# A change to a kernel

A Trainium2 kernel in Tile. Each change is traced through the code before it is run; then its result is given, and at the end why.

## The inputs

From the reference program:

~~~python
D_MODEL = 2048
BATCH = 1
SEQ = 512
DEPTH = 1
ATTN_WIDTH = D_MODEL // 2
ATTN_HEAD_DIM = 128
ATTN_HEADS = ATTN_WIDTH // ATTN_HEAD_DIM
DILATED_BRANCHES = ((128, 1), (512, 4), (2048, 16))
ROPE_THETA = 500000.0
ROPE_DIM = ATTN_HEAD_DIM // 4
HG_WIDTH = D_MODEL - ATTN_WIDTH
HG_EXPAND = 128
HG_HEADS = HG_WIDTH // HG_EXPAND
HG_CHUNK = 64
MIX_WIDTH = ATTN_WIDTH + HG_WIDTH
IN_COLS = 3 * ATTN_WIDTH + 4 * HG_WIDTH
D_FF = 4 * D_MODEL
N_MOD = 6
EPS = 1e-6
kernel_name = 'hybrid_dilated_attn_hgrn2_block'
_drawn_inputs = setup_inputs
def setup_inputs(seed: int = 0) -> dict:
    key = jax.random.key(seed)
    ks = jax.random.split(key, 20)
    f32 = jnp.float32
    nrm = lambda k, shape, scale: jax.random.normal(k, shape, f32) * scale
    gain = lambda k, shape: 1.0 + 0.05 * jax.random.normal(k, shape, f32)
    x = jax.random.normal(ks[0], (BATCH, SEQ, D_MODEL), f32)
    c = jax.random.normal(ks[1], (BATCH, D_MODEL), f32)
    positions = (jnp.arange(SEQ, dtype=jnp.int32)[None, :]
                 + jax.random.randint(ks[2], (BATCH, 1), 0, 4096, dtype=jnp.int32))
    return {
        'x': x,
        'c': c,
        'positions': positions,
        'norm1_w': gain(ks[3], (DEPTH, D_MODEL)),
        'w_ada': nrm(ks[4], (DEPTH, D_MODEL, N_MOD * D_MODEL), 0.5 * D_MODEL ** -0.5),
        'b_ada': nrm(ks[5], (DEPTH, N_MOD * D_MODEL), 0.02),
        'w_in': nrm(ks[6], (DEPTH, D_MODEL, IN_COLS), D_MODEL ** -0.5),
        'q_norm_w': gain(ks[7], (DEPTH, ATTN_HEAD_DIM)),
        'k_norm_w': gain(ks[8], (DEPTH, ATTN_HEAD_DIM)),
        'attn_out_norm_w': gain(ks[9], (DEPTH, ATTN_WIDTH)),
        'hg_lb_logits': nrm(ks[10], (DEPTH + 1, HG_WIDTH), 0.5),
        'hg_norm_w': gain(ks[11], (DEPTH, HG_EXPAND)),
        'w_out': nrm(ks[12], (DEPTH, MIX_WIDTH, D_MODEL), MIX_WIDTH ** -0.5),
        'norm2_w': gain(ks[13], (DEPTH, D_MODEL)),
        'w_ff1': nrm(ks[14], (DEPTH, D_MODEL, D_FF), D_MODEL ** -0.5),
        'w_ff2': nrm(ks[15], (DEPTH, D_FF, D_MODEL), D_FF ** -0.5),
    }
def setup_inputs(seed=0):
    import zlib
    import numpy as np
    out = dict(_drawn_inputs(seed))
    spreads = {}
    factors = {'norm1_w': 4.863,
     'q_norm_w': 8.0,
     'k_norm_w': 8.0,
     'attn_out_norm_w': 31.162,
     'hg_lb_logits': 7.483,
     'hg_norm_w': 7.366,
     'norm2_w': 8.0}
    for name, (base, spread) in spreads.items():
        noise = np.random.default_rng([zlib.crc32(name.encode()), seed]).standard_normal(out[name].shape)
        drawn = base * np.exp(spread * noise) if base else spread * noise
        out[name] = __import__('jax').numpy.asarray(drawn.astype(out[name].dtype))
    for name, factor in factors.items():
        out[name] = (out[name] * factor).astype(out[name].dtype)
    return out
~~~

## The kernel

This version passes the check below. Parts that the changes do not touch are left out, as marked.

~~~python
from contextlib import ExitStack
import concourse.bass as bass
import concourse.tile as tile
from concourse import mybir
from concourse._compat import with_exitstack
from concourse.masks import make_identity
F32 = mybir.dt.float32
F32R = mybir.dt.float32r
I32 = mybir.dt.int32
AF = mybir.ActivationFunctionType
ALU = mybir.AluOpType
AX = mybir.AxisListType
P = 128
D = 2048
S = 512
NK = D // P
NT = S // P
AH = 8
HH = 8
DH = 128
FF = 4 * D
EPS = 1e-6
MAGIC = 12582912.0
# ... lines 24 to 27 left out
NLEV = 6
QS = float(DH) ** -0.5
def _split(nc, pool, src, n=512, eng=None, scale=None):
    hi = pool.tile([P, 512], F32R, name="whi", tag="whi")[:, 0:n]
    lo = pool.tile([P, 512], F32R, name="wlo", tag="wlo")[:, 0:n]
    if scale is None:
        nc.scalar.copy(hi, src)
        _split.low = (eng or nc.vector).tensor_tensor(lo, src, hi.bitcast(F32), op=ALU.subtract)
    else:
        nc.scalar.activation(hi, src, AF.Copy, scale=scale)
        _split.low = nc.vector.scalar_tensor_tensor(lo, src, scale, hi.bitcast(F32), op0=ALU.mult, op1=ALU.subtract)
    return hi, lo
@with_exitstack
def hybrid_block(ctx, tc, x, c, positions, norm1_w, w_ada, b_ada, w_in, q_norm_w, k_norm_w,
# ... lines 42 to 48 left out
    win_v = w_in[0].rearrange("(k p) n -> p k n", p=P)
# ... lines 50 to 52 left out
    const = ctx.enter_context(tc.tile_pool(name="const", bufs=1))
    pw = ctx.enter_context(ExitStack())
    wr = pw.enter_context(tc.tile_pool(name="wr", bufs=4))
    pa = ctx.enter_context(ExitStack())
    ca = pa.enter_context(tc.tile_pool(name="ca", bufs=1))
    dr = ctx.enter_context(tc.tile_pool(name="dr", bufs=1, space=bass.MemoryType.DRAM))
    ps = ctx.enter_context(tc.tile_pool(name="ps", bufs=4, space=bass.MemoryType.PSUM))
    def bank(name, tag="bg"):
        return ps.tile([P, 512], F32, name=name, tag=tag)
    ident = const.tile([P, P], F32, name="ident")
    make_identity(nc, ident)
    mhalf = const.tile([P, 32], F32, name="mhalf")
    pool.memset(mhalf, -0.5)
    sc = const.tile([P, NK], F32, name="sc")
    dve.memset(sc, 0.0)
    act.activation(sc, sc, AF.Sigmoid)
    crow = ca.tile([P, P], F32, name="crow", tag="rows")
# ... lines 70 to 74 left out
    n1c = const.tile([P, NK], F32, name="n1c")
    dve.tensor_copy(n1c, ps_c[:, NK:2 * NK])
    bcol = const.tile([P, 96], F32, name="bcol")
# ... lines 78 to 80 left out
    rows = ca.tile([P, P], F32, name="rows", tag="rows")
    pool.memset(rows, 0.0)
    posi = ca.tile([NT, P], I32, name="posi")
# ... lines 84 to 88 left out
    cols = const.tile([P, 48], F32, name="cols")
    n2c, aoc, hgc, posc = cols[:, 0:16], cols[:, 16:24], cols[:, 40:41], cols[:, 44:48]
    rw = ca.tile([P, 2, 32], F32, name="rw")
    wcol = ca.tile([P, 2], F32, name="wcol")
# ... lines 93 to 96 left out
    lnc_sb = ca.tile([P, 512], F32, name="lnc_sb")
    pool.dma_start(lnc_sb, lnc)
    hgm = ca.tile([P, NLEV, 32], F32, name="hgm")
    pool.dma_start(hgm, hgmask.rearrange("p (l t) -> p l t", t=32))
    ifq = ca.tile([P, 16], F32, name="ifq")
    pool.dma_start(ifq, inv_freq.broadcast_to([P, 16]))
    asked, marks = [None], []
    def gemv(view, vec, col0, n=512, early=False):
        accs = [(work("acc") if early else gv.tile([P, 512], F32, name="acc"))[:, 0:n] for _ in range(2)]
        nk = 512 // n
        for k0 in range(0, NK, nk):
            raw = slot("araw") if early else gv.tile([P, 512], F32, name="araw", bufs=4)
# ... lines 109 to 120 left out
    def run_all(g):
        for _ in g:
            pass
        return gemv.acc
    def to_cols(accs, dst):
        nb = accs[0].shape[1] // P
        parts = 1 if nb == 4 else 2
        if parts == 1:
            dve.tensor_tensor(accs[0], accs[0], accs[1], op=ALU.add)
        yield
        pc = bank("pc")
        for j in range(nb):
            for u in range(parts):
                c = (j * parts + u) * P
                pe.transpose(pc[:, c:c + P], accs[u][:, j * P:(j + 1) * P], ident)
        for j in range(nb):
            c = pc[:, j * parts * P:(j + 1) * parts * P]
            act.activation(c, c, AF.Copy, accum_out=dst[:, j:j + 1])
    g1c = const.tile([P, NK], F32, name="g1c")
    s1c = const.tile([P, NK], F32, name="s1c")
    g2c = const.tile([P, NK], F32, name="g2c")
    s2c = const.tile([P, NK], F32, name="s2c")
    gcol = const.tile([P, NK], F32, name="gcol")
    def mod_cols(kind, b, dst, nw, n=512, early=False):
        for _ in gemv(ada_v, sc, kind * D + b * n, n, early):
            yield
        nb = n // P
        d = dst[:, b * nb:(b + 1) * nb]
        yield from to_cols(gemv.acc, d)
        dve.tensor_tensor(d, d, bcol[:, kind * NK + b * nb:kind * NK + (b + 1) * nb], op=ALU.add)
        if nw is not None:
            mod_cols.last = dve.scalar_tensor_tensor(d, d, 1.0, nw[:, b * nb:(b + 1) * nb], op0=ALU.add, op1=ALU.mult)
        yield
    def mod_rows(kind, dst, lag=3):
        col = gcol
        for b in range(4):
            yield from mod_cols(kind, b, col, None)
        for _ in range(lag):
            yield
        pr = bank("pr")
        pe.transpose(pr[0:NK, 0:P], col, ident)
        row = work("row")
        act.copy(row[0:NK, 0:P], pr[0:NK, 0:P])
        nc.sync.dma_start(dst.rearrange("o (r p) -> (o r) p", p=P), row[0:NK, 0:P])
        yield
    evacuated = []
    def load_w(view, k0, c0, n=512, eng=None, ahead=True, raws=None, behind=False, cast_behind=False, gain=None):
        with tc.high_priority() if ahead else ExitStack():
            raw = wr.tile([P, 2, n], F32, name="wraw", tag="raw", bufs=4)
            with tc.issue_after(marks[-3].ins) if behind else ExitStack():
                nc.sync.dma_start(raw, view[:, k0:k0 + 2, c0:c0 + n])
            if raws is not None:
                raws[:] = [raw[:, 0], raw[:, 1]]
            with tc.issue_after(evacuated[0].ins) if cast_behind and evacuated else ExitStack():
                return [_split(nc, wr, raw[:, j], n, eng if j else None, None if gain is None else gain[:, k0 + j:k0 + j + 1])
                        for j in range(2)]
    def tok_mm(banks, hi, lo, whi, wlo, first, last):
        for ti in range(NT):
            ts = slice(ti * P, (ti + 1) * P)
            pe.matmul(banks[ti], lhsT=hi[:, ts], rhs=whi, start=first, stop=False)
            pe.matmul(banks[ti], lhsT=hi[:, ts], rhs=wlo, start=False, stop=False)
            pe.matmul(banks[ti], lhsT=lo[:, ts], rhs=whi, start=False, stop=last)
    def ch_mm(banks, hi, lo, whi, wlo, first, last):
        for j in range(len(banks)):
            js = slice(j * P, (j + 1) * P)
            pe.matmul(banks[j], lhsT=whi[:, js], rhs=hi, start=first, stop=False)
            pe.matmul(banks[j], lhsT=whi[:, js], rhs=lo, start=False, stop=False)
            pe.matmul(banks[j], lhsT=wlo[:, js], rhs=hi, start=False, stop=last)
    def rstd_of(dst, ss, n, inv_n):
        dve.tensor_scalar(dst, ss, inv_n, EPS, op0=ALU.mult, op1=ALU.add)
        pool.tensor_tensor(dst, dst, mhalf[:, 0:n], op=ALU.pow)
    io = pa.enter_context(tc.tile_pool(name="io", bufs=30))
    pk = ctx.enter_context(ExitStack())
    gv = pk.enter_context(tc.tile_pool(name="gv", bufs=2))
    wk = pk.enter_context(tc.tile_pool(name="wk", bufs=8))
    atp = pk.enter_context(tc.tile_pool(name="atp", bufs=1))
    sm = pk.enter_context(tc.tile_pool(name="sm", bufs=4))
    edge = ctx.enter_context(tc.tile_pool(name="edge", bufs=1, side="right"))
    edge.tile([P, 24], F32, name="edge_pad")
    ph1 = ctx.enter_context(ExitStack())
    ph0 = ctx.enter_context(ExitStack())
    hp1 = ph1.enter_context(tc.tile_pool(name="hp1", bufs=1, side="right"))
    hp0 = ph0.enter_context(tc.tile_pool(name="hp0", bufs=1, side="right"))
    def slot(name, dt=F32):
        return io.tile([P, 512], dt, name=name, tag="io")
    def work(name, dt=F32):
        return wk.tile([P, 512], dt, name=name, tag="wk")
    def pair(i):
        return [(hp0, hp1)[i % 2].tile([P, S], F32R, name=f"{c}{i}", tag=f"{c}{i}") for c in ("hi", "lo")]
    def split_to(hl, src):
        act.copy(hl[0], src)
        dve.tensor_tensor(hl[1], src, hl[0].bitcast(F32), op=ALU.subtract)
# ... lines 213 to 215 left out
    def first_groups(c_f, c_q, before, after):
        bt = [bank("prj", tag="mm") for _ in range(4)]
        bc = [bank("prc") for _ in range(2)]
        for k0 in range(0, NK, 2):
            before(k0)
            wt = load_w(win_v, k0, c_f, ahead=False, gain=g1c)
            wc = load_w(win_v, k0, c_q, 256, None, ahead=False, gain=g1c)
            for j in range(2):
                k = k0 + j
                ch_mm(bt, hhi[k], hlo[k], *wt[j], k == 0, k == NK - 1)
                ch_mm(bc, hhi[k], hlo[k], *wc[j], k == 0, k == NK - 1)
            after(k0)
        return bt, bc
    shift_done, behind = set(), []
    def shift_gen(b):
        yield from mod_cols(0, b, s1c, None, 512, True)
        shift_done.add(b)
    def shift_block(k0):
        behind.extend((k0, k0 + 1))
        for _ in range(8):
            bg_step()
        while k0 == NK - 2 and len(shift_done) < 4:
            bg_step()
        for k in [k for k in behind if k // 4 in shift_done]:
            shifted(k)
            behind.remove(k)
    def shifted(k):
        for d in (hhi[k], xnT[k]):
            act.activation(d, xnT[k], AF.Identity, scale=g1c[:, k:k + 1], bias=s1c[:, k:k + 1])
        dve.tensor_tensor(hlo[k], xnT[k], hhi[k].bitcast(F32), op=ALU.subtract)
    bgw = []
    def bg_step():
        while bgw:
            try:
                return next(bgw[0])
            except StopIteration:
                bgw.pop(0)
    tasks = []
    def tick(n=1):
        for _ in range(n):
            while tasks:
                try:
                    next(tasks[0])
                    break
                except StopIteration:
                    tasks.pop(0)
    owed = [0.0]
    def project(c0, mm, rate=1.85, after=None):
        banks = [bank("prj", tag="mm") for _ in range(4)]
        for k0 in range(0, NK, 2):
# ... lines 266 to 280 left out
    def split_mix():
        if len(mixp) == NK or mix[korder[len(mixp)]] is None:
            return False
        mixp.append(pair(len(mixp)))
        split_to(mixp[-1], mix[korder[len(mixp) - 1]])
        return True
    def split_early(k):
        if k >= 8 and len(mixp) < k - 1:
            split_mix()
    def evac(banks, name):
        ts = []
        for ti in range(NT):
            t = slot(name)
            with tc.high_priority():
                evacuated[:] = [act.copy(t, banks[ti])]
            ts.append(t)
        return ts
    def qk_norm(ts, i, rs):
        for ti in range(NT):
            jk = wk.tile([P, 512], F32, name="jk", tag="ev", bufs=2)
# ... lines 301 to 305 left out
            r = sm.tile([P, 4, 4, 16], F32, name="rot", bufs=2)
# ... lines 307 to 322 left out
    def qk(c0, name, i):
        ts = evac(project(c0, tok_mm), name)
        rs = sm.tile([P, NT, 4], F32, name=f"rs{i}", bufs=2)
        bgw.insert(0, qk_norm(ts, i, rs))
        return ts if i else (ts, rs)
    def attention(qr, ks, vs):
        qs, rsq = qr
        place = {3: (0, 0), 2: (1, 0), 0: (1, 384), 1: (2, 0)}
        def heads_t(h):
            tT = []
            for i, src in enumerate((qs, ks)):
                pt = bank("ptq")
                for ti in range(NT):
                    pe.transpose(pt[:, ti * P:(ti + 1) * P], src[ti][:, h * DH:(h + 1) * DH], ident)
                t = work("qT")
                act.activation(t, pt, AF.Copy, scale=wcol[:, i:i + 1])
                tT.append(t)
            return tT
        def scores(h, qT, kT):
            lsum = sm.tile([P, NT], F32, name="lsum")
            m = sm.tile([P, NT], F32, name="m")
# ... lines 344 to 373 left out
        def values(h, p_sb, lsum):
            hs = slice(h * DH, (h + 1) * DH)
            po = bank("po")
            for ti in range(NT):
                b, o = place[ti]
                for sj in range(ti + 1):
                    pe.matmul(po[:, ti * P:(ti + 1) * P], lhsT=p_sb[b][:, o + sj * P:o + (sj + 1) * P],
                              rhs=vs[sj][:, hs], start=sj == 0, stop=sj == ti)
            dve.reciprocal(lsum, lsum)
            for ti in range(NT):
                dve.tensor_scalar(qs[ti][:, hs], po[:, ti * P:(ti + 1) * P], lsum[:, ti:ti + 1], None, op0=ALU.mult)
# ... lines 385 to 400 left out
    def attention_norm(aos):
        ssa = sm.tile([P, NT, 2], F32, name="ssa", bufs=1)
        ra = sm.tile([P, NT], F32, name="ra", bufs=1)
        for ti in range(NT):
            for u in range(2):
                jk = wk.tile([P, 512], F32, name="jk", tag="ev", bufs=2)
                act.activation(jk, aos[u][ti], AF.Square, accum_out=ssa[:, ti, u:u + 1])
        dve.tensor_reduce(ra, ssa, axis=AX.X, op=ALU.add)
# ... lines 409 to 413 left out
    def attention_out(aos):
        for u in range(2):
            for h in range(4):
                to_mix(u * 4 + h, aos[u], slice(h * DH, (h + 1) * DH), aoc[:, u * 4 + h:u * 4 + h + 1])
                yield
    def to_mix(k, src, hs, wcol):
        pt = bank("ptm")
        for ti in range(NT):
            pe.transpose(pt[:, ti * P:(ti + 1) * P], src[ti][:, hs], ident)
        mix[k] = slot("mix")
        act.activation(mix[k], pt, AF.Identity, scale=wcol)
    at_bufs = []
    def forget(hd, src, f, bias=0.0):
        act.activation(f, src, AF.Sigmoid, bias=bias)
        dve.tensor_scalar(f, f, omlb[:, hd:hd + 1], lb[:, hd:hd + 1], op0=ALU.mult, op1=ALU.add)
    def hgrn_q(ht):
# ... lines 430 to 436 left out
        for q in qs:
            sg = wk.tile([P, 512], F32, name="sg", tag="ev", bufs=2)
# ... lines 439 to 442 left out
    def blocks32(dst, lhs, rhs):
        for b in range(16):
            r0 = (b % 4) * 32
            bs = slice(b * 32, b * 32 + 32)
            pe.matmul(dst[r0:r0 + 32, (b // 4) * 32:(b // 4) * 32 + 32], lhsT=lhs[:, bs], rhs=rhs[:, bs],
                      start=True, stop=True)
    def hgrn_head(h, f, q, vs, ss, lead):
        hs = slice(h * DH, (h + 1) * DH)
        AT = at_bufs[h % 2]
        far_sb = atp.tile([P, 6, P], F32, name="far_sb")
# ... lines 453 to 455 left out
        near = sm.tile([P, 4, 32], F32, name="near", bufs=2)
        def level(L):
            with tc.high_priority(offset=400):
                return level_ops(L)
# ... lines 460 to 476 left out
        def masked(src, l0, nl):
            mt = work("mt")[:, 0:nl * P].rearrange("p (l b t) -> p l b t", l=nl, t=32)
            for l in range(nl):
                dve.tensor_tensor(mt[:, l], src[:, l], hgm[:, l0 + l:l0 + l + 1].broadcast_to([P, 4, 32]), op=ALU.mult)
            if nl == 4:
                dve.tensor_tensor(mt[:, 0:2], mt[:, 0:2], mt[:, 2:4], op=ALU.add)
            return mt
# ... lines 484 to 536 left out
        for u in range(2):
            pe.matmul(pE[:, u * 256:(u + 1) * 256], lhsT=z256[:, u * P:(u + 1) * P], rhs=z256[:, 256:512], start=True, stop=True)
        act.copy(far_sb[:, 2:6].rearrange("p b t -> p (b t)"), pE)
        yield
        if h == 2:
            yield
        tile_of = {(i, i): AT[:, i] for i in range(4)}
        for i, at in enumerate(((0, 1), (2, 3), (0, 2), (0, 3), (1, 2), (1, 3))):
            tile_of[at] = far_sb[:, i]
        po = bank("pho")
        for ti in range(NT):
            for sj in range(ti + 1):
                pe.matmul(po[:, ti * P:(ti + 1) * P], lhsT=tile_of[(sj, ti)], rhs=vs[sj][:, hs],
                          start=sj == 0, stop=sj == ti)
        act.copy(f, po)
        for ti in range(NT):
            t = slice(ti * P, (ti + 1) * P)
            act.activation(q[:, t], f[:, t], AF.Square, accum_out=ss[:, h, ti:ti + 1])
        yield
    def hgrn(fs, qs, vs, rs, lead=0):
        ss = sm.tile([P, 4, NT], F32, name="hss", bufs=2)
        for h in range(4):
            yield from hgrn_head(h, fs[h], qs[h], vs, ss, 0 if h else lead)
        rstd_of(rs.rearrange("p t h -> p (t h)"), ss.rearrange("p t h -> p (t h)"), 16, 1.0 / DH)
    def hg_gate(ht):
        gb = project(6144 + ht * 512, tok_mm, after=split_early if ht else None)
        gs = []
        for ti in range(NT):
            g = slot("gg")
            with tc.high_priority():
                evacuated[:] = [act.copy(g, gb[ti])]
            gs.append(g)
        for g in gs:
            sg = wk.tile([P, 512], F32, name="sg", tag="ev", bufs=2)
            act.activation(sg, g, AF.Tanh, scale=0.5)
            dve.tensor_scalar(sg, sg, 0.5, 0.5, op0=ALU.mult, op1=ALU.add)
            dve.tensor_tensor(g, g, sg, op=ALU.mult)
        return gs
    def hg_out(ht, gs, os_, rs):
        def normed(h):
            hs = slice(h * DH, (h + 1) * DH)
            for ti in range(NT):
                dve.scalar_tensor_tensor(gs[ti][:, hs], os_[h][:, ti * P:(ti + 1) * P], rs[:, h, ti:ti + 1],
                                         gs[ti][:, hs], op0=ALU.mult, op1=ALU.mult)
        def turned(h):
            to_mix(8 + ht * 4 + h, gs, slice(h * DH, (h + 1) * DH), hgc)
# ... lines 583 to 602 left out
    gate1 = dr.tile([1, D], F32, name="gate1")
    gate2 = dr.tile([1, D], F32, name="gate2")
# ... lines 605 to 608 left out
    for i in range(2):
        at = ca.tile([P, 4, P], F32, name=f"AT{i}")
        pool.memset(at, 0.0)
        at_bufs.append(at)
    def keep(banks, name, scale=1.0):
        ts = []
        for b in banks:
            t = slot(name)
            act.activation(t, b, AF.Copy, scale=scale)
            ts.append(t)
        return ts
    def shift_through(col0):
        yield from gemv(win_v, s1c, col0, early=col0 < 4096 + 512)
        col = sm.tile([P, 8], F32, name="scol", bufs=2)
        yield from to_cols(gemv.acc, col[:, 0:4])
        for h in range(4):
            if col0 == 3072:
                dve.tensor_scalar(col[:, 4 + h:5 + h], col[:, h:h + 1], QS, None, op0=ALU.mult)
                sg = wk.tile([P, 512], F32, name="sg", tag="ev", bufs=2)
                act.activation(sg, hq0[h], AF.Sigmoid, scale=1.0 / QS, bias=col[:, h:h + 1])
                dve.scalar_tensor_tensor(hq0[h], hq0[h], col[:, 4 + h:5 + h], sg, op0=ALU.add, op1=ALU.mult)
            else:
                f, hd = ((f0, h), (f1, 4 + h))[(col0 - 4096) // 512]
                forget(hd, f[h], f[h], col[:, h:h + 1])
        yield
    def first_stage(c_f, c_q):
        order = mybir.EngineType
        with tc.manual_schedule(engines={order.PE, order.SP, order.Activation, order.DVE}):
            return first_steps(c_f, c_q)
    def first_steps(c_f, c_q):
        scz = slot("scz").rearrange("p (k m) -> p k m", m=32)
        rbc = work("rbc")
        pool.memset(scz, 0.0)
        xs = [[slot("xs") for _ in range(4)] for _ in range(NT)]
        ssx = sm.tile([P, NT, 4], F32, name="ssx", bufs=1)
        rx = sm.tile([P, NT], F32, name="rx", bufs=1)
        xT, raws, wraws, accs, parts = [], {}, {}, {}, {}
        on_pe = (0, 1, 3, 5)
        def fetch_block(b):
            raws[b] = []
            for p in range(8):
                raw = gv.tile([P, 512], F32, name="araw", bufs=4) if p % 4 == 3 else slot("araw")
                raw = raw.rearrange("p (k n) -> p k n", n=256)
                asked[0] = nc.sync.dma_start(raw, ada_v[:, 2 * p:2 * p + 2, D + b * 256:D + (b + 1) * 256])
                raws[b].append(raw)
        def fetch_pair(k0):
            wraws[k0] = []
            for c, n in ((c_f, 512), (c_q, 256)):
                raw = wr.tile([P, 2, n], F32, name="wraw", tag="raw", bufs=4)
                asked[0] = nc.sync.dma_start(raw, win_v[:, k0:k0 + 2, c:c + n])
                wraws[k0].append(raw)
        def split_w(k):
            parts[k] = [_split(nc, wr, raw[:, k % 2], raw.shape[2], None, g1c[:, k:k + 1]) for raw in wraws[k - k % 2]]
        def split_x(ks):
            for k in ks:
                hl = pair(k)
                hhi.append(hl[0])
                hlo.append(hl[1])
                split_to(hl, xT[k])
        def squares(q):
            for ti in range(NT):
                jk = work("jk")
                with tc.issue_after(sc_ready.ins), tc.issue_after(sig_ready.ins):
                    if ti == NT - 1:
                        dve.tensor_tensor_reduce(jk, xs[ti][q], xs[ti][q], op0=ALU.mult, op1=ALU.add, scale=1.0, scalar=0.0,
                                                 accum_out=ssx[:, ti, q:q + 1])
                    else:
                        act.activation(jk, xs[ti][q], AF.Square, accum_out=ssx[:, ti, q:q + 1])
        def turn_x(q):
            for j in range(4):
                pt = bank("ptx", tag="mm")
                for ti in range(NT):
                    pe.transpose(pt[:, ti * P:(ti + 1) * P], xs[ti][q][:, j * P:(j + 1) * P], ident)
                t = slot("xT")
                dve.tensor_copy(t, pt)
                xT.append(t)
        def summed(b, rounds):
            if b not in accs:
                accs[b] = bank("gp")
            for r in rounds:
                for j in range(4):
                    k = 4 * r + j
                    pe.matmul(accs[b][32 * j:32 * j + 32, 0:256], lhsT=scz[:, k], rhs=raws[b][k // 2][:, k % 2],
                              start=r == 0, stop=r == 3)
        def summed_out(b):
            t = work("acc")[:, 0:256]
            act.copy(t, accs[b][:, 0:256])
            pc = bank("pc")
            for j in range(2):
                pe.transpose(pc[:, j * P:(j + 1) * P], t[:, j * P:(j + 1) * P], ident)
            dve.tensor_reduce(g1c[:, 2 * b:2 * b + 2], pc[:, 0:256].rearrange("p (j a m) -> p j a m", j=2, m=32)[:, :, :, 0],
                              axis=AX.X, op=ALU.add)
            finish_scale(b)
        def finish_scale(b):
            d = g1c[:, 2 * b:2 * b + 2]
            dve.tensor_tensor(d, d, bcol[:, NK + 2 * b:NK + 2 * b + 2], op=ALU.add)
            mod_cols.last = dve.scalar_tensor_tensor(d, d, 1.0, n1c[:, 2 * b:2 * b + 2], op0=ALU.add, op1=ALU.mult)
        def gathered(b):
            accs[b] = [work("acc")[:, 0:256] for _ in range(2)]
            for k in range(NK):
                raw, acc = raws[b][k // 2][:, k % 2], accs[b][k % 2]
                if k < 2:
                    dve.tensor_scalar(acc, raw, sc[:, k:k + 1], None, op0=ALU.mult)
                else:
                    dve.scalar_tensor_tensor(acc, raw, sc[:, k:k + 1], acc, op0=ALU.mult, op1=ALU.add)
        def gathered_out(b):
            for _ in to_cols(accs[b], g1c[:, 2 * b:2 * b + 2]):
                pass
            finish_scale(b)
        def token_scale():
            pr = bank("prow")
            for ti in range(NT):
                pe.transpose(pr[:, ti * P:(ti + 1) * P], rx[:, ti:ti + 1].broadcast_to([P, P]), ident)
            act.copy(rbc, pr)
        def scale_x(ks):
            for k in ks:
                dve.tensor_tensor(xT[k], xT[k], rbc, op=ALU.mult)
        for q in range(4):
            for ti in range(NT):
                asked[0] = nc.sync.dma_start(xs[ti][q], x_t[:, ti, q * 512:(q + 1) * 512])
        for q in range(4):
            squares(q)
            turn_x(q)
            if q == 0:
                dve.tensor_copy(scz[:, :, 0], sc)
                fetch_block(0)
                fetch_pair(0)
            if q:
                split_x((2 * q - 2, 2 * q - 1))
        fetch_block(1)
        fetch_pair(2)
        summed(0, range(4))
        summed_out(0)
        split_w(0)
        dve.tensor_reduce(rx, ssx, axis=AX.X, op=ALU.add)
        rstd_of(rx, rx, NT, 1.0 / D)
        split_w(1)
        fetch_block(2)
        bt = [bank("prj", tag="mm") for _ in range(4)]
        bc = [bank("prc") for _ in range(2)]
        def dense(k, between=None):
            fine, coarse = parts.pop(k)
            first, last = k == 0, k == NK - 1
            for n, (hs, w) in enumerate(((hhi, 0), (hlo, 0), (hhi, 1))):
                for banks, ws in ((bt, fine), (bc, coarse)):
                    for j in range(len(banks)):
                        pe.matmul(banks[j], lhsT=ws[w][:, j * P:(j + 1) * P], rhs=hs[k], start=first and n == 0,
                                  stop=last and n == 2)
                if n == 1 and between:
                    between()
        def next_scale(b):
            if b in on_pe:
                summed_out(b)
            elif b < 8:
                gathered_out(b)
        for k0 in range(0, NK, 2):
            b = k0 // 2 + 1
            if k0 + 4 < NK:
                fetch_pair(k0 + 4)
            if b + 2 < 8:
                fetch_block(b + 2)
            if 2 * b + 4 < NK:
                split_x((2 * b + 4, 2 * b + 5))
            if b < 8 and b not in on_pe:
                gathered(b)
            dense(k0)
            if b in on_pe:
                summed(b, range(4))
            if k0 == 0:
                token_scale()
            elif k0 < NK - 2 and b in on_pe:
                scale_x(range(k0, k0 + 4))
            elif k0 == NK - 2:
                scale_x((0, 1, 2, 3))
            dense(k0 + 1, lambda: next_scale(b))
            for k in (k0 + 2, k0 + 3):
                if k < NK:
                    split_w(k)
        scale_x(range(12, NK))
        xnT[:] = xT
        for _ in range(16):
            bg_step()
        return bt, bc, rbc
    def staggered(a, b, n_a, n_b):
        for g, n in ((a, n_a), (b, n_b)):
            for _ in range(n):
                next(g)
                yield
        yield from a
        yield from b
    bgw.append(staggered(shift_through(4096), shift_through(3072), NK + 1, 6))
    xnT = []
    bt, bc, rbc = first_stage(4096, 3072)
    f0 = keep(bt, "f")
    hq0 = keep(bc, "gq", QS)
    for t in f0 + hq0:
        pool.tensor_tensor(t, t, rbc, op=ALU.mult)
    with tc.issue_after(mod_cols.last.ins):
        posf = ca.tile([NT, P], F32, name="posf")
        dve.tensor_copy(posf, posi)
        ps_v = bank("ps_v")
        pe.transpose(ps_v[:, 0:P], rows, ident)
        pe.transpose(ps_v[:, P:P + NT], posf, ident[0:NT, 0:NT])
        dve.tensor_copy(cols[:, 0:41], ps_v[:, 0:41])
        dve.tensor_copy(posc, ps_v[:, P:P + NT])
        lbm = ca.tile([P, 8], F32, name="lbm")
        lbe = ca.tile([P, 16], F32, name="lbe")
        lb = ca.tile([P, 8], F32, name="lb")
        omlb = ca.tile([P, 8], F32, name="omlb")
# ... lines 818 to 826 left out
        rot_w = ca.tile([P, 2, 4, NT, 16], F32, name="rot_w")
        cosT, sinT = (work(n)[:, 0:NT * 16].rearrange("p (t f) -> p t f", f=16) for n in ("cosT", "sinT"))
        rp = work("rp")
        ang, rem, half, co = (rp[:, i * 64:(i + 1) * 64] for i in range(4))
        for ti in range(NT):
# ... lines 832 to 855 left out
        for i in range(2):
            for j, (tab, h) in enumerate(((cosT, 0), (sinT, 1), (cosT, 1), (sinT, 0))):
                w = rw[:, i:i + 1, h * 16:(h + 1) * 16].broadcast_to([P, NT, 16])
                pool.tensor_tensor(rot_w[:, i, j], tab, w, op=ALU.mult)
    bt, bc = first_groups(4096 + 512, 3072 + 256, lambda k0: None, shift_block)
    f1 = keep(bt, "f")
    hq0 += keep(bc, "gq", QS)
    for t in f1 + hq0[2:]:
        pool.tensor_tensor(t, t, rbc, op=ALU.mult)
    later.insert(0, shift_through(4096 + 512))
    ordered = ctx.enter_context(ExitStack())
    ordered.enter_context(tc.manual_schedule(engines={mybir.EngineType.PE}))
    hrs = [sm.tile([P, 4, NT], F32, name=f"hrs{i}", bufs=1) for i in range(2)]
# ... lines 869 to 871 left out
    bgw[:] = later
    tasks.append(hgrn(f0, hq0, hv0, hrs[0], 3))
    q0 = qk(0, "aq", 0)
    k0_ = qk(1024, "ak", 1)
# ... lines 876 to 878 left out
    hv1 = evac(project(5120 + 512, tok_mm), "gi")
    tasks.append(hgrn(f1, hq1, hv1, hrs[1]))
    q1 = qk(512, "aq", 0)
    k1 = qk(1024 + 512, "ak", 1)
# ... lines 883 to 885 left out
    tasks.append(attention_norm((q0[0], q1[0])))
    tasks.append(hg_out(0, gs, f0, hrs[0]))
    tasks.append(attention_out((q0[0], q1[0])))
    gs = hg_gate(1)
    tasks.append(hg_out(1, gs, f1, hrs[1]))
    while bgw:
        bg_step()
    def project_out(q, rate, after):
        banks = [bank("prj", tag="bg" if q % 2 and i < 2 else "mm") for i in range(4)]
        for i0 in range(0, NK, 2):
            for j, (whi, wlo) in enumerate(load_w(wout_v, korder[i0], q * 512, cast_behind=q == 0 and i0 == 2)):
                i = i0 + j
                while q == 0 and len(mixp) <= i:
                    if not split_mix():
                        tick()
                while q == 0 and split_mix():
                    pass
                tok_mm(banks, *mixp[i], whi, wlo, i == 0, i == NK - 1)
                tick(2 if q == 0 and i < 10 else 1)
                owed[0] += rate
                while owed[0] >= 1.0:
# ... lines 907 to 910 left out
    def nothing(i):
        pass
# ... lines 913 to 917 left out
    up = pw.enter_context(tc.tile_pool(name="up", bufs=1))
    xr = pw.enter_context(tc.tile_pool(name="xr", bufs=4))
    up_ = ctx.enter_context(ExitStack())
    gp = up_.enter_context(tc.tile_pool(name="gp", bufs=1))
    x1p = up_.enter_context(tc.tile_pool(name="x1p", bufs=1))
    gv = up_.enter_context(tc.tile_pool(name="gv2", bufs=2))
    wk = gv
    gate1_bc = gp.tile([P, D], F32, name="gate1_bc", tag="gate")
    for q in range(4):
        qs_ = slice(q * 512, (q + 1) * 512)
        nc.sync.dma_start(gate1_bc[:, qs_], gate1[:, qs_].broadcast_to([P, 512]))
    bgw.append(mod_rows(5, gate2, 7))
    x1 = [[x1p.tile([P, 512], F32, name=f"x1_{ti}_{q}") for q in range(4)] for ti in range(NT)]
    x1d = dr.tile([S, D], F32, name="x1d").rearrange("(t p) d -> p t d", p=P)
    ss2 = const.tile([P, NT, 4], F32, name="ss2")
    r2 = const.tile([P, NT], F32, name="r2")
    uT = [up.tile([P, S], F32, name=f"u{k}") for k in range(NK)]
    h2 = [None] * NK
    def x1_transposed(q, tag):
        for _ in range(3 if q < 3 else 2):
            yield
        for j in range(4):
            k = q * 4 + j
            pt = bank("pt2", tag=tag)
            for ti in range(NT):
                pe.transpose(pt[:, ti * P:(ti + 1) * P], x1[ti][q][:, j * P:(j + 1) * P], ident)
            act.activation(uT[k], pt, AF.Copy, scale=g2c[:, k:k + 1])
            yield
    def u_split(k):
        if k < 12:
            h2[k] = pair(k)
            split_to(h2[k], uT[k])
    def residual(q, banks):
        qs_ = slice(q * 512, (q + 1) * 512)
        with tc.high_priority():
            for ti in (2, 3, 0, 1) if q % 2 else range(NT):
                act.copy(x1[ti][q], banks[ti])
        for ti in range(NT):
            t = x1[ti][q]
            dve.tensor_tensor(t, t, gate1_bc[:, qs_], op=ALU.mult)
            dve.tensor_tensor(t, t, xin[ti], op=ALU.add)
            act.activation(xin[ti], t, AF.Square, accum_out=ss2[:, ti, q:q + 1])
            pool.dma_start(x1d[:, ti, qs_], t)
    for q in range(4):
        xin = []
        for ti in range(NT):
            t = xr.tile([P, 512], F32, name="xin", tag="x")
# ... lines 965 to 972 left out
    dve.tensor_reduce(r2, ss2, axis=AX.X, op=ALU.add)
    rstd_of(r2, r2, NT, 1.0 / D)
    def first_hidden():
        banks = [bank("f1") for _ in range(4)]
        accs = [gv.tile([P, 512], F32, name="acc") for _ in range(2)]
        rbc = gv.tile([P, 512], F32, name="rbc", bufs=1)
        raws = []
        for k0 in range(0, NK, 2):
# ... lines 981 to 1003 left out
        for j in range(4):
            r = xr.tile([P, 512], F32, name="relu", tag="x")
            dve.tensor_tensor(r, banks[j], rbc, op=ALU.mult)
            act.activation(r, r, AF.Relu, bias=bias[:, j:j + 1])
            yield r
    def h2_finish(k, rbc):
        dve.tensor_tensor(uT[k], uT[k], rbc, op=ALU.mult)
        act.activation(h2[k][0], uT[k], AF.Identity, bias=s2c[:, k:k + 1])
        act.activation(uT[k], uT[k], AF.Identity, bias=s2c[:, k:k + 1])
        dve.tensor_tensor(h2[k][1], uT[k], h2[k][0].bitcast(F32), op=ALU.subtract)
    def hidden(g):
        banks = [bank("f1", tag="mm" if g % 2 else "bg") for _ in range(4)]
        for k0 in range(0, NK, 2):
            for j, (whi, wlo) in enumerate(load_w(ff1_v, k0, g * 512)):
                k = k0 + j
                ch_mm(banks, *h2[k], whi, wlo, k == 0, k == NK - 1)
                if 2 <= k < 14:
                    tick()
        for j in range(4):
            r = xr.tile([P, 512], F32, name="relu", tag="x")
            act.activation(r, banks[j], AF.Relu)
            yield r
    NG = FF // 512
    FORMS = 7
    PLAIN = 4
    KG = 4
    def forms_in_dram(name, n, forms=FORMS):
        return [dr.tile([n * forms * P, 512], F32, name=f"{name}_{c}d").rearrange("(g i p) n -> g i p n", i=forms, p=P)
                for c in ("hi", "lo")]
    fparts, hparts = forms_in_dram("f", NG), forms_in_dram("h", KG, 8)
    def split_out(fs, a, b, stage, in_place, dst, behind=None):
        hi = stage()[:, 0:b - a]
        lo = fs[:, a:b].bitcast(F32R) if in_place else stage()[:, 0:b - a]
        act.copy(hi, fs[:, a:b])
        dve.tensor_tensor(lo, fs[:, a:b], hi.bitcast(F32), op=ALU.subtract)
        with tc.issue_after(behind[-1].ins) if behind else ExitStack():
            for d, t in zip(dst, (hi, lo)):
                pool.dma_start(d.rearrange("i p n -> p i n"), t.rearrange("p i a t -> p i (a t)").bitcast(F32))
    def make_forms(fs, dst, g, stage, in_place=False, behind=None):
        a21, a11, a22, a12, s1, s2, s4 = (fs[:, i] for i in range(FORMS))
        dve.tensor_tensor(s1, a21, a22, op=ALU.add)
        dve.tensor_tensor(a21, a11, a21, op=ALU.subtract)
        dve.tensor_tensor(s2, s1, a11, op=ALU.subtract)
        dve.tensor_tensor(s4, a12, s2, op=ALU.subtract)
        yield
        for a, b in ((0, 2), (2, 4), (4, 6), (6, 7)):
            split_out(fs, a, b, stage, in_place, [d[g, a:b] for d in dst], behind)
            yield
    def block(fs, j):
        return fs[:, j % 2 * 2:j % 2 * 2 + 2, j // 2]
    def halves(t):
        return t.rearrange("p (s t) -> p s t", t=256)
    def plain_forms():
        return stg.tile([P, FORMS, 2, 256], F32, name="fs", bufs=1)
    def plain_stage():
        return stg.tile([P, 2, 2, 256], F32R, name="part", bufs=5)
    def input_forms(u):
        xf = stg.tile([P, 4, 2, 256], F32, name="xf", bufs=1)
# ... lines 1062 to 1075 left out
    sm2 = const.tile([P, 4], F32, name="f1bias")
    st_ = ctx.enter_context(ExitStack())
    for g in range(PLAIN):
        rs = list(hidden(g) if g else first_hidden())
        if g == 0:
            up_.close()
            stg = st_.enter_context(tc.tile_pool(name="stg", bufs=1, reuse_waits="tile"))
# ... lines 1083 to 1096 left out
    for n, b in (("raw12", 4), ("spl3", 1), ("s15", 1), ("raw22", 4), ("spl1", 1), ("spl2", 1), ("s67", 1), ("raw21", 4),
                 ("fs2", 1), ("stA", 3), ("raw11", 4), ("spl0", 1), ("stB", 1), ("fp", 4)):
        pools[n] = ctx.enter_context(tc.tile_pool(name=n, bufs=b, reuse_waits="tile"))
        if n[0:2] in ("s1", "s6"):
            for i in n[1:3]:
                for t in range(2):
                    s_[int(i), t] = pools[n].tile([P, 512], F32, name=f"s{i}{t}")
# ... lines 1104 to 1107 left out
    NC = NG // KG
    def operand(src, c, i):
        if src is hparts and i in (4, 2):
# ... lines 1111 to 1113 left out
        for h in range(0, KG, 2):
            for o, d, n in zip(out_, src, "hl"):
                t = pools["fp"].tile([P, 2, 2, 256], F32R, name=f"F{n}")
# ... lines 1117 to 1122 left out
    def weights(view, g0, c0, order):
        w = {}
        second = ((1, 1), (0, 1)) if order[1] == 3 else ((0, 1), (1, 1))
        with tc.high_priority():
            for e, n in ((0, 0), *second, (1, 0)):
                for u in range(KG):
                    w[u, e, n] = raw = pools[f"raw{e + 1}{n + 1}"].tile([P, 2, 512], F32, name="raw2")
                    nc.sync.dma_start(raw, view[:, g0 + u, e, :, c0 + n * 512:c0 + (n + 1) * 512])
        return w
    split_done, cast_done, loads = [], [], []
    def sum_of(dst, a, b, first, tie):
        with tc.issue_after(split_done[7 if first else -2].ins) if first or tie else ExitStack():
            dve.tensor_tensor(dst, a, b, op=ALU.subtract)
    def part(i, u, w, first, tie):
# ... lines 1137 to 1146 left out
        hi = pools[f"spl{u}"].tile([P, 2, 512], F32R, name="vhi")
        lo = pools[f"spl{u}"].tile([P, 2, 512], F32R, name="vlo")
        cast_done.append(act.copy(hi, src))
        split_done.append(dve.tensor_tensor(lo, src, hi.bitcast(F32), op=ALU.subtract))
        return hi, lo
    def product(i, src, c, ws, tag, by_tile, nxt):
        banks = [bank("f2", tag=tag) for _ in range(2)]
        fh, fl = operand(src, c, i)
        ahead = []
        def mm(u, whi, wlo, ts_):
            for a in range(2):
                for t in ts_:
                    ts = slice(t * P, (t + 1) * P)
                    first, end = u + a == 0, u + a == KG
                    pe.matmul(banks[t], lhsT=fh[u][a][:, ts], rhs=whi[:, a], start=first, stop=False)
                    pe.matmul(banks[t], lhsT=fh[u][a][:, ts], rhs=wlo[:, a], start=False, stop=False)
                    pe.matmul(banks[t], lhsT=fl[u][a][:, ts], rhs=whi[:, a], start=False, stop=end)
# ... lines 1164 to 1176 left out
    def stage():
        staged[0] += 1
        return pools["stB" if staged[0] % 4 == 0 else "stA"].tile([P, 2, 2, 256], F32R, name="part2")
    def turn(b, n, cs):
        fs = pools["fs2"].tile([P, FORMS, 2, 256], F32, name="fs2")
# ... lines 1182 to 1210 left out
    def turned(*a):
        tasks.append(turn(*a))
        while len(tasks) > 1:
            tick()
        tick()
    def after(cs):
        return {1: cs[5], 5: cs[6], 6: cs[1], 7: cs[7]}
    def gated(y, q, r, n, t):
        d = sums[r, n, t]
        dve.tensor_tensor(y, y, gates[q][:, n], op=ALU.mult)
        dve.tensor_tensor(d, d, y, op=ALU.add)
    def place(q, r, n, t):
        return slice(2 - 2 * r + t, 3 - 2 * r + t), slice(q * 1024 + n * 512, q * 1024 + (n + 1) * 512)
    def residual_in(q):
        if not gates:
            t = pools["fs2"].tile([P, FORMS, 2, 256], F32, name="gate2", tag="fs2")
            gates.extend(t[:, 2 * i:2 * i + 2].rearrange("p i a t -> p i (a t)") for i in range(2))
        act.dma_start(gates[q], gate2[:, q * 1024:(q + 1) * 1024].rearrange("o (n c) -> o n c", n=2)
                      .broadcast_to([P, 2, 512]))
        yield
        for (r, n, t), d in sums.items():
            ti, cs = place(q, r, n, t)
            act.dma_start(d, x1d[:, ti, cs].rearrange("p o n -> p (o n)"))
            yield
    def store(q, r, n, t):
        ti, cs = place(q, r, n, t)
        nc.sync.dma_start(o_t[:, ti, cs].rearrange("p o n -> p (o n)"), sums[r, n, t])
    def finish(q, i, t, b):
        A = {j: accs7[j, t] for j in order}
# ... lines 1240 to 1264 left out
    def part_of(item):
        stage_, blk, j, i = item
        if j == 0:
            part_of.w = weights(ff1_s, 0, blk * 1024, order_of(item)) if stage_ == 1 else \
                weights(ff2_s, blk[1] * KG, blk[0] * 1024, order)
        w, first = part_of.w, blk == PLAIN // 2
        def call(u):
            with tc.high_priority() if first and j < 2 else ExitStack():
                return part(i, u, w, first, stage_ == 1)
        return call
    def order_of(item):
        return first_order if item[1] == PLAIN // 2 else order
# ... lines 1277 to 1283 left out
    for item, following in zip(items, items[1:] + [None]):
# ... lines 1285 to 1288 left out
        if item == (2, (0, 0), 0, 1):
# ... lines 1290 to 1292 left out
            late = ctx.enter_context(tc.tile_pool(name="late", bufs=1, side="right", reuse_waits="tile"))
            accs7 = {(i, t): late.tile([P, 512], F32, name=f"a{i}{t}") for i in (3, 4, 2) for t in range(2)}
            accs7 |= {(i, t): ts[t] for i, ts in after(cs).items() for t in range(2)}
            sums = {(r, n, t): late.tile([P, 512], F32, name=f"d{r}{n}{t}")
# ... lines 1297 to 1330 left out
_INS = ['x', 'c', 'positions', 'norm1_w', 'w_ada', 'b_ada', 'w_in', 'q_norm_w', 'k_norm_w', 'attn_out_norm_w',
        'hg_lb_logits', 'hg_norm_w', 'w_out', 'norm2_w', 'w_ff1', 'w_ff2']
_OUTS = [((1, S, D), 'float32')]
def _constants():
# ... lines 1335 to 1352 left out
    return {"lnc": lnc, "hgmask": np.tile(m, (4, 1)), "inv_freq": inv}
def _program(arrays):
    import concourse.bacc as bacc
    nc = bacc.Bacc("TRN2", target_bir_lowering=False, num_devices=1)
    args = [nc.dram_tensor(n, a.shape, mybir.dt.from_np(a.dtype), kind="ExternalInput").ap()
            for n, a in arrays.items()]
    args.append(nc.dram_tensor("out_0_dram", _OUTS[0][0], F32, kind="ExternalOutput").ap())
    with tile.TileContext(nc, schedule_with_timeline_sim=True) as tc:
        hybrid_block(tc, *args)
    return nc
def kernel(**inputs):
    import numpy as np
    from concourse.bass_utils import run_bass_kernel_spmd
    arrays = {f"in_{n}_dram": np.ascontiguousarray(inputs[n]) for n in _INS}
    arrays.update({f"in_{n}_dram": np.ascontiguousarray(a) for n, a in _constants().items()})
    nc = _program(arrays)
    r = run_bass_kernel_spmd(nc, [arrays], core_ids=[0])
    return r.results[0]["out_0_dram"]
~~~

## The check

Each version is built for the chip and then run in the instruction-level simulator with its race detector on. The run must end, and the outputs must be finite and agree with the reference within bounds. A version can fail by a data race, a semaphore race, a deadlock, NaN or inf, wrong values, a read of memory that it has not written, or a refusal by the build. The simulator fills memory that was never written with NaN and refuses most reads of bytes that still belong to an earlier tile. Tile gives a tile its slot at its first write; tiles of one tag take their slots in the order in which the code first writes them, while other ready work may be reordered; a deadlock over slots is found when the kernel is built. The race detector takes semaphore waits and drains, with what follows from them, as order. Queue order serves between TensorE's matmuls and transposes, except in the row-tile case below; on another engine it does not order a compute instruction's write after an earlier compute instruction's read, whatever the distance. It also counts as data races, when nothing orders them, two engines on one PSUM bank and 32-partition quadrant, reads included; two matmuls from different row tiles of one tiling mode into one bank and quadrant; and two Pool instructions in which different Q7 cores both read or both write the same 16 partitions, the cores being counted from each operand's start partition. A wait on an engine's compute instruction covers its earlier compute instructions. Most reads of SBUF or PSUM bytes last written under another tensor's name are refused, padding included.

## Change 1, to the kernel above

~~~diff
--- before.py
+++ after.py
@@ -637,17 +637,16 @@
             return first_steps(c_f, c_q)
     def first_steps(c_f, c_q):
         scz = slot("scz").rearrange("p (k m) -> p k m", m=32)
-        rbc = work("rbc")
         pool.memset(scz, 0.0)
         xs = [[slot("xs") for _ in range(4)] for _ in range(NT)]
         ssx = sm.tile([P, NT, 4], F32, name="ssx", bufs=1)
         rx = sm.tile([P, NT], F32, name="rx", bufs=1)
-        xT, raws, wraws, accs, parts = [], {}, {}, {}, {}
+        raws, wraws, accs, parts = {}, {}, {}, {}
         on_pe = (0, 1, 3, 5)
         def fetch_block(b):
             raws[b] = []
             for p in range(8):
-                raw = gv.tile([P, 512], F32, name="araw", bufs=4) if p % 4 == 3 else slot("araw")
+                raw = gv.tile([P, 512], F32, name="araw", bufs=4) if p % 4 == 3 else (work if p % 4 == 1 else slot)("araw")
                 raw = raw.rearrange("p (k n) -> p k n", n=256)
                 asked[0] = nc.sync.dma_start(raw, ada_v[:, 2 * p:2 * p + 2, D + b * 256:D + (b + 1) * 256])
                 raws[b].append(raw)
@@ -655,7 +654,7 @@
             wraws[k0] = []
             for c, n in ((c_f, 512), (c_q, 256)):
                 raw = wr.tile([P, 2, n], F32, name="wraw", tag="raw", bufs=4)
-                asked[0] = nc.sync.dma_start(raw, win_v[:, k0:k0 + 2, c:c + n])
+                (pool if k0 > 2 else nc.sync).dma_start(raw, win_v[:, k0:k0 + 2, c:c + n])
                 wraws[k0].append(raw)
         def split_w(k):
             parts[k] = [_split(nc, wr, raw[:, k % 2], raw.shape[2], None, g1c[:, k:k + 1]) for raw in wraws[k - k % 2]]
@@ -664,7 +663,7 @@
                 hl = pair(k)
                 hhi.append(hl[0])
                 hlo.append(hl[1])
-                split_to(hl, xT[k])
+                split_to(hl, xnT[k])
         def squares(q):
             for ti in range(NT):
                 jk = work("jk")
@@ -674,14 +673,19 @@
                                                  accum_out=ssx[:, ti, q:q + 1])
                     else:
                         act.activation(jk, xs[ti][q], AF.Square, accum_out=ssx[:, ti, q:q + 1])
-        def turn_x(q):
-            for j in range(4):
-                pt = bank("ptx", tag="mm")
-                for ti in range(NT):
-                    pe.transpose(pt[:, ti * P:(ti + 1) * P], xs[ti][q][:, j * P:(j + 1) * P], ident)
-                t = slot("xT")
-                dve.tensor_copy(t, pt)
-                xT.append(t)
+        def scale_x(q, on_act):
+            for ti in range(NT):
+                if ti in on_act:
+                    act.activation(xs[ti][q], xs[ti][q], AF.Copy, scale=rx[:, ti:ti + 1])
+                else:
+                    dve.tensor_scalar(xs[ti][q], xs[ti][q], rx[:, ti:ti + 1], None, op0=ALU.mult)
+        def turn_x(q, j, tag="bg"):
+            pt = bank("ptx", tag=tag)
+            for ti in range(NT):
+                pe.transpose(pt[:, ti * P:(ti + 1) * P], xs[ti][q][:, j * P:(j + 1) * P], ident)
+            t = slot("xnT")
+            (dve.tensor_copy if q == 1 else act.copy)(t, pt)
+            xnT.append(t)
         def summed(b, rounds):
             if b not in accs:
                 accs[b] = bank("gp")
@@ -715,35 +719,36 @@
             for _ in to_cols(accs[b], g1c[:, 2 * b:2 * b + 2]):
                 pass
             finish_scale(b)
-        def token_scale():
-            pr = bank("prow")
-            for ti in range(NT):
-                pe.transpose(pr[:, ti * P:(ti + 1) * P], rx[:, ti:ti + 1].broadcast_to([P, P]), ident)
-            act.copy(rbc, pr)
-        def scale_x(ks):
-            for k in ks:
-                dve.tensor_tensor(xT[k], xT[k], rbc, op=ALU.mult)
         for q in range(4):
             for ti in range(NT):
                 asked[0] = nc.sync.dma_start(xs[ti][q], x_t[:, ti, q * 512:(q + 1) * 512])
         for q in range(4):
             squares(q)
-            turn_x(q)
             if q == 0:
                 dve.tensor_copy(scz[:, :, 0], sc)
-                fetch_block(0)
-                fetch_pair(0)
-            if q:
-                split_x((2 * q - 2, 2 * q - 1))
+        dve.tensor_reduce(rx, ssx, axis=AX.X, op=ALU.add)
+        rstd_of(rx, rx, NT, 1.0 / D)
+        fetch_block(0)
+        fetch_pair(0)
+        scale_x(0, (0, 1))
+        summed(0, (0, 1))
+        turn_x(0, 0, "mm")
+        turn_x(0, 1, "mm")
+        split_x((0,))
+        scale_x(1, ())
+        summed(0, (2, 3))
+        summed_out(0)
+        turn_x(0, 2, "mm")
+        turn_x(0, 3, "mm")
         fetch_block(1)
         fetch_pair(2)
-        summed(0, range(4))
-        summed_out(0)
+        for j in range(4):
+            turn_x(1, j, "mm")
         split_w(0)
-        dve.tensor_reduce(rx, ssx, axis=AX.X, op=ALU.add)
-        rstd_of(rx, rx, NT, 1.0 / D)
+        split_x((1,))
         split_w(1)
         fetch_block(2)
+        split_x((2, 3))
         bt = [bank("prj", tag="mm") for _ in range(4)]
         bc = [bank("prc") for _ in range(2)]
         def dense(k, between=None):
@@ -765,30 +770,30 @@
             b = k0 // 2 + 1
             if k0 + 4 < NK:
                 fetch_pair(k0 + 4)
-            if b + 2 < 8:
-                fetch_block(b + 2)
-            if 2 * b + 4 < NK:
-                split_x((2 * b + 4, 2 * b + 5))
+            if k0 in (0, 4):
+                scale_x(2 + k0 // 4, range(NT))
+            if 0 < k0 < NK - 2:
+                split_x((k0 + 2, k0 + 3))
             if b < 8 and b not in on_pe:
                 gathered(b)
             dense(k0)
             if b in on_pe:
                 summed(b, range(4))
-            if k0 == 0:
-                token_scale()
-            elif k0 < NK - 2 and b in on_pe:
-                scale_x(range(k0, k0 + 4))
-            elif k0 == NK - 2:
-                scale_x((0, 1, 2, 3))
+            if k0 in (2, 6):
+                turn_x(2 + k0 // 6, 0)
+                turn_x(2 + k0 // 6, 1)
             dense(k0 + 1, lambda: next_scale(b))
+            if k0 in (2, 6):
+                turn_x(2 + k0 // 6, 2)
+                turn_x(2 + k0 // 6, 3)
+            if b + 2 < 8:
+                fetch_block(b + 2)
             for k in (k0 + 2, k0 + 3):
                 if k < NK:
                     split_w(k)
-        scale_x(range(12, NK))
-        xnT[:] = xT
         for _ in range(16):
             bg_step()
-        return bt, bc, rbc
+        return bt, bc
     def staggered(a, b, n_a, n_b):
         for g, n in ((a, n_a), (b, n_b)):
             for _ in range(n):
@@ -798,11 +803,9 @@
         yield from b
     bgw.append(staggered(shift_through(4096), shift_through(3072), NK + 1, 6))
     xnT = []
-    bt, bc, rbc = first_stage(4096, 3072)
+    bt, bc = first_stage(4096, 3072)
     f0 = keep(bt, "f")
     hq0 = keep(bc, "gq", QS)
-    for t in f0 + hq0:
-        pool.tensor_tensor(t, t, rbc, op=ALU.mult)
     with tc.issue_after(mod_cols.last.ins):
         posf = ca.tile([NT, P], F32, name="posf")
         dve.tensor_copy(posf, posi)
@@ -860,8 +863,6 @@
     bt, bc = first_groups(4096 + 512, 3072 + 256, lambda k0: None, shift_block)
     f1 = keep(bt, "f")
     hq0 += keep(bc, "gq", QS)
-    for t in f1 + hq0[2:]:
-        pool.tensor_tensor(t, t, rbc, op=ALU.mult)
     later.insert(0, shift_through(4096 + 512))
     ordered = ctx.enter_context(ExitStack())
     ordered.enter_context(tc.manual_schedule(engines={mybir.EngineType.PE}))
~~~

### Trace

1. The diff, hunk by hunk.
   - `rbc = work("rbc")` and `xT` go; `xnT`, the outer list, is filled directly.
   - `fetch_block`: pieces p=1 and 5 move from tag `io` to tag `wk`; p=3 and 7 stay in `gv`; p=0, 2, 4, 6 stay in `io`.
   - `fetch_pair`: for `k0 > 2` the load goes out on `pool`, and `asked[0]` is no longer set there.
   - `split_x` reads `xnT[k]`.
   - A new `scale_x(q, on_act)` multiplies `xs[ti][q]` by `rx` in place; `turn_x(q, j, tag)` turns one block, evacuated by DVE for q=1 and by ACT otherwise.
   - `token_scale` and the old `scale_x` go; `rx` is computed before the first transposes; `summed(0)` is cut in two.
   - The loop gets new places for scaling, turning, splitting and `fetch_block`.
   - The two Pool multiplications by `rbc` go, and `first_stage` returns two values.

2. Algebra. Formerly `hhi`/`hlo` split the raw x, and `f0`, `hq0`, `f1` were multiplied by `rbc` at the end. Now `scale_x` puts the row factor into `xs[ti][q]`, whose partitions are tokens, so `rx[:, ti:ti + 1]` is the right per-partition scalar. Does a second group still need `rbc`? `first_groups` uses the same `hhi[k]`, `hlo[k]` with `gain=g1c`, now normalised, so the removed second loop must go too. `shifted` reads `xnT[k]`, which was normalised x before and is now. `hq0` keeps its `QS`. The factor is applied once everywhere; only fp32 rounding differs.

3. Which indices exist when read? `xnT` grows in the order (0,0),(0,1),(0,2),(0,3), q=1, then q=2 at k0=2 (`2 + 2 // 6` = 2) and q=3 at k0=6 (`2 + 6 // 6` = 3). Scaling of q=2 is at k0=0 and of q=3 at k0=4 (`2 + 4 // 4`), each before its turn. Splits: 0, 1, (2,3), then k0=2 gives (4,5), k0=6 gives (8,9), k0=12 gives (14,15). Entries 8 and 9 were made at k0=2, 12 and 13 at k0=6 for use at k0=10. `dense(4)` follows the split at k0=2. All 16 pairs are appended in order.

4. `rx` itself: `ssx` receives all 16 accumulator columns in the `squares` loop; `dve.tensor_reduce(rx, ssx...)` follows, then Pool's pow. Does the in-place scaling overtake a square of the same tile? ACT and DVE squares both read `xs`, and both are inputs of `rx`, which `scale_x` reads; Tile's tracked dependencies add the write-after-read edges. An ACT `Copy` with a `[128,1]` scale is an fp32 affine input that the Trainium skill's ScalarE page allows; the DVE form has one tensor input and one pointer scalar. Both are legal.

5. Tag `io`, 30 slots. scz 1 + xs 16 = 17; block 0 adds 4 = 21; xnT 0..3 gives 25, less xs q0 (4) and block 0 (4) = 17; block 1 makes 21; xnT 4..7 25, less xs q1 = 21; block 2 makes 25. At k0=0 block 1 is consumed, 21, and block 3 makes 25. At k0=2 block 2 goes, four xnT come, xs q2 goes, block 4 comes: 25. At k0=6 the same with q3: 25. Even without the early releases the peak through xnT 4 is 30, and xnT 5 waits for releases by earlier-ordered instructions. No cycle.

6. Tag `wk`, 8 slots, now without the long-lived `rbc`. The 16 `jk` tiles rotate and have no later readers. Block tiles hold 2 per block; after `fetch_block(2)` blocks 1 and 2 hold 4. `fetch_block(3)` comes after `summed(1)`. `summed_out` takes one `acc`, `gathered` two. The peak is about 4 + 2, under 8. The `gv` tag `araw` has 4: blocks 0 and 1 fill it, block 2 follows both halves of `summed(0)`, block 3 follows `summed(1)`. Closed by `if b + 2 < 8: fetch_block(b + 2)` standing after the consumer of block b.

7. Fetch coverage: 0, 1, 2 before the loop, then b=1..5 fetch 3..7 at the end of the iteration. `gathered(2)` at k0=2 reads block 2; `gathered(7)` at k0=12 reads block 7, fetched at k0=8. Every block is written before it is read.

8. Pool loads into `raw`, 4 slots. Pairs 0 and 2 fill them on SP. `fetch_pair(4)` at k0=0 needs the release by `split_w(0)` and `split_w(1)`, already in the code. Could Pool's queue head block the pow that those splits indirectly need? The splits need ACT, whose earlier `scale_x` needs `rx`, so the pow must precede the load. The pow is written first, and the load has no slot until the splits release one; the scheduler cannot place it ahead. `fetch_pair(6)` follows `split_w(2)`, `split_w(3)` likewise. The shapes [128,2,512] and [128,2,256] fp32 involve no transpose, so a GpSimd queue is allowed. Its completion is waited for by semaphore, which the Trainium skill's DMA page demands.
   `asked[0]` still names the last SP load of a block; its use inside `gemv` is left out, yet it is never None after the x loads.

9. PSUM. Tag `mm`, 4 banks: q0 takes four, q1 rotates on them as ACT evacuates, then `bt` takes all four after DVE's q1 copies. Those copies depend on nothing later. Tag `bg`: `gp` and `pc` for block 0 are released, `bc` keeps 2 banks, leaving 2. At k0=2 turns (2,0) and (2,1) take both, `pc` of `gathered_out(2)` waits for ACT's copy of (2,0), which stands earlier in ACT's order, then turns (2,2) and (2,3) follow. At k0=4 `gp` plus `pc` fit. No wait points forward in the fixed PE/ACT/DVE order.

10. The cut `summed(0, (0, 1))` … `summed(0, (2, 3))` keeps `start=r == 0` and `stop=r == 3`. Between them PE writes only `ptx` banks. The Trainium skill's PSUM page limits a starting matmul's clearing to its own bank and quadrants, so no bit of `gp` is cleared. The four j use four column quadrants with full row groups, so no row-tile conflict arises. `scz` column 0 is copied before, and its other columns are memset.

11. Fixed engine order at the head: PE waits for block 0 in `summed(0, (0, 1))`, whose SP loads need 21 `io` slots and drained `jk` slots only. `summed_out(0)` needs ACT after the copies of turns (0,0) and (0,1), already earlier on PE. `split_w(0)` reads `g1c` columns 0 and 1 from `summed_out(0)`; `split_w(2)` reads columns 2 and 3 from `next_scale(1)` inside `dense(1)`. `whi`/`wlo` have 4 slots and refill only after `dense(0)` and `dense(1)`. No cycle.

12. Weighing: no fault was found. The riskiest new access is the Pool load into the shared `raw` slots under partly fixed ordering, closed by `split_w` of the pair two earlier standing before each `fetch_pair`. The `bg` banks at k0=2 come next, closed by the earlier ACT copies. The forecast is a pass, with a remainder for left-out lines.

Verdict before the run: it passes the check (chance of passing: 87 in 100).

### Result

The version passed the check.

## Why change 1 passed

A near version deadlocked:

~~~text
DeadlockException: Deadlock detected!
Tile wraw_690 (needed by I-691, InstDMACopy from kernel.py::657) is waiting for a slot of tag 'raw' of pool 'wr' (bufs=4); all of that tag's slots are held by wraw_454, wraw_456, wraw_555, wraw_557.
Tile xnT_615 (needed by I-616, InstTensorCopy from kernel.py::687) is waiting for a slot of tag 'io' of pool 'io' (bufs=30); all of that tag's slots are held by araw_438, araw_440, araw_442, araw_446, araw_448, araw_450, araw_539, araw_541, araw_543, araw_547, araw_549, araw_551, scz_183, xnT_293, xnT_300, xnT_331, xnT_338, xnT_365, xnT_372, xnT_379, xnT_386, xnT_608, xs_187, xs_188, xs_191, xs_192, xs_195, xs_196, xs_199, xs_200.
[cut]
~~~

From that version to this one:

~~~diff
--- before.py
+++ after.py
@@ -647,5 +647,5 @@
             raws[b] = []
             for p in range(8):
-                raw = gv.tile([P, 512], F32, name="araw", bufs=4) if p % 4 == 3 else slot("araw")
+                raw = gv.tile([P, 512], F32, name="araw", bufs=4) if p % 4 == 3 else (work if p % 4 == 1 else slot)("araw")
                 raw = raw.rearrange("p (k n) -> p k n", n=256)
                 asked[0] = nc.sync.dma_start(raw, ada_v[:, 2 * p:2 * p + 2, D + b * 256:D + (b + 1) * 256])
@@ -769,6 +769,4 @@
         for k0 in range(0, NK, 2):
             b = k0 // 2 + 1
-            if b + 2 < 8:
-                fetch_block(b + 2)
             if k0 + 4 < NK:
                 fetch_pair(k0 + 4)
@@ -789,4 +787,6 @@
                 turn_x(2 + k0 // 6, 2)
                 turn_x(2 + k0 // 6, 3)
+            if b + 2 < 8:
+                fetch_block(b + 2)
             for k in (k0 + 2, k0 + 3):
                 if k < NK:
~~~

The easiest break was tag `io`, with its 30 slots, at `turn_x(2, …)` in trip k0=2. Each of the four turns takes a new `xnT` slot, while the four q2 `xs` tiles stay in use until the last turn's transposes.

This version holds 1 `scz`, 8 `xnT`, 8 `xs` and 4 for block 3, since block 2 was already consumed by `gathered(2)`. That is 21, and the turns bring it to 25. Two edits keep it so: `(work if p % 4 == 1 else slot)("araw")` leaves 4 `io` pieces per block, and `fetch_block(b + 2)` stands after the turns.

The near version took 6 pieces per block and fetched at the top of the trip. Its message lists 12 `araw`, 1 `scz`, 8 `xnT`, `xnT_608` and 8 `xs`: 30. The two `araw` groups are likely blocks 3 and 4. `xnT_615` is then likely the second q2 turn. Block 3 is freed by `summed(3)` and the q2 `xs` by the fourth turn, both later in the fixed order. `wraw_690` likely waits on `split_w` behind the same stall.

By count either edit alone would fit at this point, 29 or 27 slots (not run). The rule, a slot at first write and the code's order within a tag, is Tile's; the holders come from the message.

On a chip. No chip run of this version is shown, and a pass in the simulator leaves that open.

The trace in hindsight. Steps 5 and 6 decided it: the `io` recount (25 at k0=2 and k0=6) and `fetch_block` standing after the consumer and the turns. Those numbers hold.

Step 11, "split_w(0) reads `g1c` columns 0 and 1": it reads column 0 alone, through `g1c[:, k:k + 1]`; column 1 is read by `split_w(1)`. Likewise "columns 2 and 3" for `split_w(2)`: column 2 alone.

Step 11, "21 `io` slots and drained `jk` slots only": block 0 also takes two `gv` slots, at p=3 and 7.

Step 12 ranks the `raw` slots first; the near run shows `io` was the tighter place. The pass settles the doubts over `raw` slots and `bg` banks for this build. Step 8's remark on `asked[0]` rested on left-out lines of `gemv`.

To carry over. When prefetch tiles share a tag with tiles made later in a fixed engine order, count the tag's slots at each new allocation, and check that the needed release does not stand behind it in that order.
